# A change to a kernel

A Trainium2 kernel in Tile. Each change is traced through the code before it is run; then its result is given, and at the end why.

## The inputs

From the reference program:

~~~python
D_MODEL = 1024
BATCH = 1
SEQ = 1024
DEPTH = 1
GRID_W = 64
CTX_LEN = 256
N_DIR = 2
RET_HEADS = 4
RET_DK = 128
RET_DV = 128
RET_WIDTH = RET_HEADS * RET_DV
RET_CHUNK = 128
RWKV_HEADS = 8
RWKV_N = 64
RWKV_WIDTH = RWKV_HEADS * RWKV_N
DECAY_LORA = 32
AAA_LORA = 32
GATE_LORA = 96
D_FF = 2816
N_MOD = 9
ROPE_BASE = 10000.0
NORM_EPS = 1e-6
RET_GN_EPS = 1e-5
RWKV_GN_EPS = 64e-5
IN_SPLITS = (RET_WIDTH, 2 * RET_WIDTH, 3 * RET_WIDTH, 4 * RET_WIDTH,
             4 * RET_WIDTH + RWKV_WIDTH, 4 * RET_WIDTH + 2 * RWKV_WIDTH, 4 * RET_WIDTH + 3 * RWKV_WIDTH,
             4 * RET_WIDTH + 3 * RWKV_WIDTH + D_MODEL)
IN_WIDTH = 4 * RET_WIDTH + 3 * RWKV_WIDTH + 2 * D_MODEL
kernel_name = 'hybrid_retention_rwkv7_macaron_dit'
_first_inputs = setup_inputs
_narrow_inputs = setup_inputs
~~~

The reference program's inputs, by name, type and shape:

~~~text
x: float32 [1, 1024, 1024]
c: float32 [1, 1024]
ctx: float32 [1, 256, 1024]
c_ctx: float32 [1024]
w_mod: float32 [1, 1024, 9216]
b_mod: float32 [1, 9216]
g_ffn1: float32 [1, 1024]
ffn1_w_gate: float32 [1, 1024, 2816]
ffn1_w_up: float32 [1, 1024, 2816]
ffn1_w_down: float32 [1, 2816, 1024]
g_mix: float32 [1, 1024]
w_in: float32 [1, 1024, 5632]
ret_decay_logit: float32 [1, 2, 4]
w_ret_o: float32 [1, 512, 1024]
rwkv_mu_rkv: float32 [1, 3, 512]
rwkv_mu_x: float32 [1, 3, 1024]
rwkv_w0: float32 [1, 2, 512]
rwkv_w1: float32 [1, 2, 1024, 32]
rwkv_w2: float32 [1, 2, 32, 512]
rwkv_a0: float32 [1, 2, 512]
rwkv_a1: float32 [1, 2, 1024, 32]
rwkv_a2: float32 [1, 2, 32, 512]
rwkv_g1: float32 [1, 1024, 96]
rwkv_g2: float32 [1, 96, 512]
rwkv_k_k: float32 [1, 512]
rwkv_k_a: float32 [1, 512]
rwkv_r_k: float32 [1, 8, 64]
rwkv_ln_w: float32 [1, 512]
rwkv_ln_b: float32 [1, 512]
w_rwkv_o: float32 [1, 512, 1024]
w_out: float32 [1, 1024, 1024]
g_ffn2: float32 [1, 1024]
ffn2_w_gate: float32 [1, 1024, 2816]
ffn2_w_up: float32 [1, 1024, 2816]
ffn2_w_down: float32 [1, 2816, 1024]
g_final: float32 [1024]
~~~

## The kernel

This version passes the check below. Parts that the changes do not touch are left out, as marked.

~~~python
import math
from contextlib import ExitStack
import numpy as np
import concourse.bass as bass
import concourse.tile as tile
from concourse import mybir
from concourse.masks import make_identity
from concourse._compat import with_exitstack
F32 = mybir.dt.float32
F32R = mybir.dt.float32r
AF = mybir.ActivationFunctionType
ALU = mybir.AluOpType
PSUM = bass.MemoryType.PSUM
P = 128
D = 1024
KT = 8
TL = 1024
# ... lines 18 to 23 left out
class Kern:
# ... lines 25 to 42 left out
    def unit(self, src, shape=1):
# ... lines 44 to 47 left out
        for i in range(self.parts):
# ... lines 49 to 53 left out
            s = slice(i * n, (i + 1) * n)
            nc.scalar.activation(hi[:, s], raw, AF.Copy)
# ... lines 56 to 59 left out
    def mm3(self, ps, w, ws, x, xs, start, stop, full=None):
        mm = self.nc.tensor.matmul
        xs = (full, xs) if full else xs
        mm(ps, w[0][:, ws], x[0][xs], start=start, stop=False)
        mm(ps, w[0][:, ws], x[1][xs], start=False, stop=False)
        mm(ps, w[1][:, ws], x[0][xs], start=False, stop=stop)
    def proj(self, ps, w, u, n):
        for k in range(KT):
            self.mm3(ps, w, slice(k * P, (k + 1) * P), u, (slice(None), k, slice(0, n)), k == 0, k == KT - 1)
    def bcast_rows(self, r, nb, pp, tag="nps"):
        rb = pp.tile([P, 512], F32, tag=tag, name="nrb")[:, :nb * P]
        for j in range(nb):
            self.nc.tensor.matmul(rb[:, j * P:(j + 1) * P], r[:, j:j + 1].to_broadcast([P, P]), self.ident, start=True, stop=True)
# ... lines 73 to 86 left out
        ps = pp.tile([P, 512], F32, tag=tag, name="nps")
# ... lines 88 to 93 left out
    def modulate(self, h, u, c0, n, rb, sc, sh, pool, nt=4):
        nc = self.nc
        for k in range(KT):
# ... lines 97 to 99 left out
            if k % 2:
                nc.scalar.activation(t, t, AF.Identity, bias=sh[:, k:k + 1])
                nc.scalar.activation(hi, t, AF.Copy)
                nc.gpsimd.tensor_tensor(out=lo, in0=t, in1=hi.bitcast(F32), op=ALU.subtract)
            else:
                nc.scalar.activation(hi, t, AF.Identity, bias=sh[:, k:k + 1])
                nc.vector.scalar_tensor_tensor(out=lo, in0=t, scalar=sh[:, k:k + 1], in1=hi.bitcast(F32), op0=ALU.add, op1=ALU.subtract)
    def columns(self, names, pool, pp, eng, tag):
# ... lines 108 to 111 left out
        for nm, n in names:
            ap = self.a[nm]
# ... lines 114 to 117 left out
        ps = pp.tile([P, 512], F32, tag="tp", name="vps")
        nc.tensor.transpose(ps[:, :rows], t[:rows, :], self.ident[:rows, :rows])
        v = self.keep.tile([P, rows], F32, tag=tag, name=tag)
        nc.vector.tensor_copy(out=v, in_=ps[:, :rows])
        r = 0
        for nm, n in names:
            self.vec[nm] = v[:, r:r + n]
            r += n
    def mod_first(self, pool, pm, pp, between):
        nc = self.nc
        ps = [pm.tile([P, 512], F32, tag="modr%d" % j, name="modr%d" % j) for j in range(4)]
# ... lines 129 to 136 left out
        for j in range(4):
# ... lines 138 to 140 left out
            else:
                nc.scalar.activation(to, ps[j][:2, :], AF.Copy)
        pt = pp.tile([P, 512], F32, tag="tp", name="modt")
        for m in range(16):
            nc.tensor.transpose(pt[:, 2 * m:2 * m + 2], rows[m // 8][:, m % 8 * P:m % 8 * P + P], self.ident[:2, :2])
        return self.mod_out(0, pt, 2), self.mod_out(1, pt[:, 16:], 2)
    def mod_out(self, ch, ps, nv):
        nc = self.nc
        out = []
        for v in range(nv):
            o = self.keep.tile([P, 8], F32, tag="mod%d_%d" % (ch, v), name="mod%d_%d" % (ch, v))
            nc.vector.tensor_tensor(out=o, in0=ps[:, v:v + 2 * 8:2], in1=self.vec["b_mod"][:, ch * 8:(ch + 1) * 8], op=ALU.add)
            out.append(o)
        return out
    def mod_dve(self, ch, nv, pool, pp, tag):
        nc = self.nc
        st = {}
        def piece(hf):
            if hf == 0:
                st["ps"] = pp.tile([P, 512], F32, tag=tag, name="modps")
            ps = st["ps"]
# ... lines 162 to 179 left out
    def scale_of(self, g, m, name):
        o = self.keep.tile([P, 8], F32, tag=name, name=name)
        self.nc.vector.scalar_tensor_tensor(out=o, in0=m, scalar=1.0, in1=g, op0=ALU.add, op1=ALU.mult)
        return o
    def ffn(self, ctx, u, h, groups, wg, wu, wd, gates, G, extra=(), done=None, cut=512, two=False, **where):
        nc, tc = self.nc, self.tc
        hp = ctx.enter_context(tc.tile_pool(name="hid", bufs=G + 1, **where))
# ... lines 187 to 191 left out
        def hidden(g_, u_, grp):
# ... lines 193 to 201 left out
            nc.scalar.activation(hh, s, AF.Copy)
# ... lines 203 to 205 left out
        def down(fs, grp, o=0, w=None):
            c0, n, v = grp
            w = w or n
            for m in range(KT):
                ps = pd.tile([P, 512], F32, tag="psd", name="psd")[:, :w]
                for i, (wd_, hid) in enumerate(fs):
                    self.mm3(ps, wd_, slice(m * P, (m + 1) * P), hid, slice(o, o + w), i == 0, i == len(fs) - 1, full=slice(None))
# ... lines 213 to 232 left out
        after = []
# ... lines 234 to 255 left out
    def start(self, ctx, h, u):
# ... lines 257 to 262 left out
        self.cs = self.keep.tile([P, KT, 2], F32, tag="cs", name="cs")
        nc.scalar.activation(self.cs[:, :, 0], self.vec["c"], AF.Silu)
        nc.scalar.activation(self.cs[:, :, 1], self.vec["c_ctx"], AF.Silu)
        ssq = {c0: sp.tile([P, 4], F32, tag="ssq%d" % c0, name="ssq", bufs=1)[:, :n // P] for c0, n, v in GROUPS}
        def tokens(c0, j):
# ... lines 268 to 273 left out
            for half in range(2):
                ps = pp.tile([P, 512], F32, tag="tp", name="xps")
                for k in range(4):
                    kk = half * 4 + k
                    nc.tensor.transpose(ps[:, k * P:(k + 1) * P], xt[:, kk * P:(kk + 1) * P], self.ident)
                to, of = h[:, half * 4:half * 4 + 4, tb * P:(tb + 1) * P], ps.rearrange("p (k t) -> p k t", k=4)
                if half:
                    nc.vector.tensor_copy(out=to, in_=of)
                else:
                    nc.scalar.activation(to, of, AF.Copy)
# ... lines 284 to 291 left out
        scs = [self.scale_of(self.vec["g_ffn1"], m1[v], "sc1_%d" % v) for v in range(2)]
# ... lines 293 to 297 left out
        self.columns([("rwkv_mu_rkv", 12), ("rwkv_mu_x", 24), ("rwkv_w0", 8), ("rwkv_a0", 8), ("rwkv_k_k", 4), ("rwkv_k_a", 4),
                   ("rwkv_r_k", 4), ("rwkv_ln_w", 4), ("rwkv_ln_b", 4)], sp, pp, nc.scalar, "vec1")
    def ffn1(self, ctx, h, u, done):
        nc, tc, a = self.nc, self.tc, self.a
        gates, now = [], []
        sx = ctx.enter_context(ExitStack())
        def pools(name, bufs):
            now[:] = [sx.enter_context(tc.tile_pool(name=name, bufs=bufs, side="right")), sx.enter_context(tc.tile_pool(name=name + "p", bufs=1, space=PSUM, side="right"))]
        def swap():
            sx.close()
            pools("n2", 1)
        pools("modp", 3)
        def gate1():
            for p in self.mod_dve(2, 2, *now, "mps"):
                p()
            for v in range(2):
                g = self.keep.tile([P, 8], F32, tag="g1_%d" % v, name="g1_%d" % v)
                nc.vector.tensor_scalar(out=g, in0=self.mods[2][v], scalar1=0.5, scalar2=None, op0=ALU.mult)
                gates.append(g)
        side = [gate1]
        for ch in range(3, 9):
            side += self.mod_dve(ch, 2 if ch < 5 else 1, *now, "mps")
        side.append(swap)
        self.ffn(ctx, u, h, GROUPS, a["ffn1_w_gate"][0], a["ffn1_w_up"][0], a["ffn1_w_down"][0], lambda: gates, 1, side, lambda c0, n: done(*now, c0, n), two=True)
LAT = ((0, 512), (512, 512))
ALL = ((0, 512), (512, 512), (1024, 256))
TURN = (ALL[0], ALL[2], ALL[1])
# ... lines 325 to 330 stand in the diff
        self.dram = {}
    def scratch(self, ctx):
        pool = ctx.enter_context(self.tc.tile_pool(name="dram", bufs=1, space=bass.MemoryType.DRAM))
        for nm, shape in (("h", [P, KT, TL]), ("r", [4, P, TL]), ("k", [4, P, T]), ("v", [4, P, T]), ("kk", [4, P, T]), ("wah", [P, T]), ("wal", [P, T]), ("na0", [4, P, T]), ("na1", [4, P, T]), ("td0", [4, P, T]), ("td1", [4, P, T]),
                          ("g", [4, P, TL]), ("q", [4, P, TL]), ("rk", [4, P, T]), ("rv", [4, P, T]), ("sg", [4, P, TL]),
                          ("gret", [KT, P, TL]), ("grw", [KT, P, TL])):
            self.dram[nm] = pool.tile(shape, F32, tag=nm, name="d_" + nm)
        for i in range(2):
            self.dram["u", i] = pool.tile([P, KT, T], F32, tag="u%d" % i, name="d_u%d" % i)
        for p in range(8):
            for nm, shape in (("bv", [4, P, P]), ("y", [P, 512]), ("rw", [4, P, P])):
                self.dram[nm, p] = pool.tile(shape, F32, tag=nm + str(p), name="d_" + nm + str(p))
    def split(self, hi, lo, src, eng=None):
        nc = self.nc
        nc.scalar.activation(hi, src, AF.Copy)
        (eng or nc.vector).tensor_tensor(out=lo, in0=src, in1=hi.bitcast(F32), op=ALU.subtract)
    def zero_pads(self, pad):
        nc = self.nc
        nc.gpsimd.memset(pad[:, 0:1], 0.0)
        nc.gpsimd.memset(pad[:, TL + 1:TL + 3], 0.0)
        nc.gpsimd.memset(pad[:, PADW - 1:PADW], 0.0)
    def lora(self, u, pool, pp, pk):
        nc, K, a = self.nc, self.K, self.a
        late = []
        mx = K.vec["rwkv_mu_x"]
        for part in range(2):
# ... lines 357 to 359 left out
            if part == 0:
                for z in range(2):
                    for i, nm in enumerate(("rwkv_w1", "rwkv_a1")):
                        c0 = i * 64 + z * 32
                        nc.sync.dma_start(out=raw[:, :, c0:c0 + 32], in_=a[nm][0, z].rearrange("(k p) c -> p k c", p=P))
# ... lines 365 to 375 left out
            for w, nm in ((wa, "a"), (wb, "b")):
# ... lines 377 to 380 left out
            def pr(ps, w, c0, n):
                for k in range(KT):
                    us = (slice(None), k, slice(0, n))
                    nc.tensor.matmul(ps, w[0][:, k], u[c0][0][us], start=k == 0, stop=False)
                    nc.tensor.matmul(ps, w[0][:, k], u[c0][1][us], start=False, stop=False)
                    nc.tensor.matmul(ps, w[1][:, k], u[c0][0][us], start=False, stop=k == KT - 1)
            if part == 0:
                w2 = self.lora_weights(pool)
            pad = pool.tile([P, PADW], F32, tag="pad", name="lpad")[:ncol]
            self.zero_pads(pad)
            for c0, n in groups:
                ps = pp.tile([P, 512], F32, tag="mm", name="lps")[:ncol, :n]
                pr(ps, sp[1], c0, n)
                nc.scalar.activation(pad[:, pcol(c0):pcol(c0) + n], ps, AF.Copy)
# ... lines 395 to 399 left out
            for c0, n in groups:
                ps = pp.tile([P, 512], F32, tag="mm", name="lps")[:ncol, :n]
# ... lines 402 to 404 left out
                nc.vector.tensor_tensor(out=t, in0=pad[:, q0 - 1:q0 - 1 + n], in1=pad[:, q0 + 1:q0 + 1 + n], op=ALU.add)
                nc.vector.tensor_tensor(out=t, in0=t, in1=ps, op=ALU.add)
                if part == 0:
                    nc.scalar.activation(t[:64], t[:64], AF.Tanh)
# ... lines 409 to 417 left out
                def out(c0=c0, n=n, th=th, tl=tl):
                    for hp in range(4):
                        ps = pk.tile([P, 512], F32, tag="kk", name="gps")
                        hs = slice(hp * P, (hp + 1) * P)
# ... lines 422 to 424 left out
                        nc.scalar.activation(o, ps, AF.Copy)
# ... lines 426 to 428 left out
    def lora_weights(self, pool):
        nc, v = self.nc, self.K.vec
        w2 = pool.tile([96, 4, 512], F32R, tag="l2w", name="l2w", bufs=1)
        for q in range(4):
            src = self.a["rwkv_w2" if q < 2 else "rwkv_a2"][0, q % 2]
            raw = pool.tile([P, 512], F32, tag="lt", name="l2r")[:96]
            for b in range(3):
                nc.sync.dma_start(out=raw[32 * b:32 * b + 32], in_=src)
            nc.scalar.activation(w2[:, q], raw, AF.Copy)
            nc.gpsimd.tensor_tensor(out=w2[64:, q], in0=raw[64:], in1=w2[64:, q].bitcast(F32), op=ALU.subtract)
        self.hw0 = pool.tile([P, 16], F32, tag="hw0", name="hw0", bufs=1)
        for j, nm in enumerate(("rwkv_w0", "rwkv_a0")):
            nc.vector.tensor_scalar(out=self.hw0[:, 8 * j:8 * j + 8], in0=v[nm], scalar1=0.5, scalar2=None, op0=ALU.mult)
        self.turns = ["lraw", "lwa", "lwb"]
        return w2
    def lora_out(self, c0, n, w2, pool, pk):
        nc = self.nc
        st = {}
        def piece(q):
            if q == 0:
                st["x"] = pool.tile([96, 4, 512], F32R, tag="l2x", name="l2x", bufs=1)[:, :, :n]
                for b, s in enumerate("hlh"):
                    src = self.dram["wa" + s].rearrange("(q p) t -> p q t", p=32)[:, :, c0:c0 + n]
                    nc.sync.dma_start(out=st["x"][32 * b:32 * b + 32].bitcast(F32), in_=src)
            dst = self.dram[("td", "na")[q // 2] + str(q % 2)]
            for h0 in (0, 2):
                self.turns = self.turns[1:] + self.turns[:1]
                o = pool.tile([P, KT, P], F32, tag=self.turns[0], name="l2o", bufs=1).rearrange("p k c -> p (k c)").rearrange("p (h t) -> p h t", h=2)[:, :, :n]
                for j in range(2):
# ... lines 458 to 464 stand in the diff
        return [lambda q=q: piece(q) for q in range(4)]
    def rkv(self, u, pool, pp, pk):
        nc, K, a = self.nc, self.K, self.a
        mu = K.vec["rwkv_mu_rkv"]
        om = K.keep.tile([P, 12], F32, tag="om", name="om")
        nc.vector.tensor_scalar(out=om, in0=mu, scalar1=-1.0, scalar2=1.0, op0=ALU.mult, op1=ALU.add)
        hm = K.keep.tile([P, 12], F32, tag="hm", name="hm")
        nc.vector.tensor_scalar(out=hm, in0=mu, scalar1=0.5, scalar2=None, op0=ALU.mult)
        late = []
        def heads(j, nm, hps):
            groups = LAT if j == 0 else ALL
            ws = [K.cols(a["w_in"][0], 2048 + 512 * j + hp * P) for hp in hps]
            pads = [pool.tile([P, PADW], F32, tag="pad", name="rpad") for hp in hps]
            for pad in pads:
                self.zero_pads(pad)
            for c0, n in groups:
                for w, pad in zip(ws, pads):
                    ps = pp.tile([P, 512], F32, tag="mm", name="rps")[:, :n]
                    K.proj(ps, w, u[c0], n)
                    nc.scalar.activation(pad[:, pcol(c0):pcol(c0) + n], ps, AF.Copy)
                    for x in late[:1 + (len(late) > 99)]:
                        late.remove(x)
                        x()
            for hp, pad in zip(hps, pads):
                s = pool.tile([P, T], F32, tag="rs", name="rs", bufs=3)
                c = j * 4 + hp
# ... lines 491 to 499 stand in the diff
        for hps in (0, 1), (2, 3):
            heads(1, "k", hps)
        late += self.lora(u, pool, pp, pk)
        for j, nm in ((2, "v"), (0, "r")):
            for hp in range(4):
                heads(j, nm, (hp,))
        for x in late:
            x()
    def unit_keys(self, hp, k, pool, pp):
        nc, K = self.nc, self.K
        kc = K.vec["rwkv_k_k"][:, hp:hp + 1]
        for c0, n in ALL:
            ks = k[:, c0:c0 + n]
            sq, x, y = (pool.tile([P, 512], F32, tag="kk%d" % i, name="kk%d" % i, bufs=1)[:, :n] for i in range(3))
            nc.scalar.activation(sq, ks, AF.Square, scale=kc)
            ps = pp.tile([P, 512], F32, tag="kk", name="kkps")[:, :n]
            nc.tensor.matmul(ps, self.cst["blk"], sq, start=True, stop=True)
            nc.vector.tensor_scalar(out=x, in0=ps, scalar1=1e-24, scalar2=None, op0=ALU.max)
            nc.scalar.activation(sq, x, AF.Sqrt)
            nc.vector.reciprocal(out=y, in_=sq)
            nc.vector.tensor_tensor(out=sq, in0=y, in1=y, op=ALU.mult)
            nc.vector.tensor_tensor(out=x, in0=sq, in1=x, op=ALU.mult)
            nc.vector.tensor_scalar(out=x, in0=x, scalar1=-0.5, scalar2=1.5, op0=ALU.mult, op1=ALU.add)
# ... lines 523 to 534 left out
        ps = pp.tile([P, 512], F32, tag="f", name="fps")[:, :n]
        self.K.proj(ps, self.K.cols(self.a["w_in"][0], col), u, n)
        return ps
    def qkvg(self, u, pool, pp):
        nc, a = self.nc, self.a
        for c0, n, u in self.groups(TURN, u, True):
            lat = c0 < TL
            if lat:
# ... lines 543 to 546 left out
            for hd in range(4):
                for i, nm in enumerate(("q", "rk", "rv", "sg")):
                    if i in (0, 3) and not lat:
# ... lines 550 to 552 left out
                    if i == 3:
                        nc.scalar.activation(t, ps, AF.Tanh, scale=0.5)
                        nc.vector.scalar_tensor_tensor(out=t, in0=t, scalar=1.0, in1=ps, op0=ALU.add, op1=ALU.mult)
                    else:
                        nc.scalar.activation(t, ps, AF.Copy)
                    if i < 2 and lat:
# ... lines 559 to 565 left out
                    nc.sync.dma_start(out=self.dram[nm][hd, :, c0:c0 + n], in_=t)
    def gates(self, u, pool, pp):
        for c0, n, u in self.groups(LAT[::-1], u, True):
            for m0, nm in ((3584, "gret"), (4608, "grw")):
                for m in range(8):
                    ps = self.block(u, n, m0 + m * P, pp)
                    g = pool.tile([P, 512], F32, tag="gs", name="gs")
                    self.nc.scalar.activation(g, ps, AF.Tanh, scale=0.5)
                    self.nc.sync.dma_start(out=self.dram[nm][m, :, c0:c0 + n], in_=g)
def host_consts():
# ... lines 576 to 593 left out
    for z in range(2):
        ta, tr = (t if z == 0 else 63 - t), t
        ja, jr = (j if z == 0 else 63 - j), j
        for e in range(2):
            A, R = slice(ab(e), ab(e) + 64), slice(64 - ab(e), 128 - ab(e))
            for rows, js in ((A, ja), (R, jr)):
                msk[rows, z, e, A] = (js < ta) if z == 0 else (js > ta)
                msk[rows, z, e, R] = (js <= tr) if z == 0 else (js > tr)
    return {"cos": cos, "sin": sin, "idx": idx, "dqe": np.ascontiguousarray(dqe), "dif": dif, "tri": tri, "blk": blk, "msk": msk}
C = 64
def ab(c):
    return 0 if c % 2 else 64
CE = math.exp(-0.5)
PAIRS = ([8, 9] + list(range(8)), [9, 8] + list(range(7, -1, -1)))
class Rwkv(Mixer):
    def consts_b(self, keep):
        nc, K, a, cst = self.nc, self.K, self.a, self.cst
        v = K.vec
        self.ka2 = keep.tile([P, 8], F32, tag="ka2", name="ka2")
        nc.vector.tensor_scalar(out=self.ka2[:, 0:4], in0=v["rwkv_k_a"], scalar1=-1.0, scalar2=None, op0=ALU.mult)
        nc.vector.tensor_scalar(out=self.ka2[:, 4:8], in0=v["rwkv_k_a"], scalar1=-1.0, scalar2=1.0, op0=ALU.mult, op1=ALU.add)
        self.cc = keep.tile([P, 2], F32, tag="cc", name="cc")
        nc.vector.memset(self.cc[:, 0:1], -0.5 * CE)
        nc.vector.memset(self.cc[:, 1:2], 0.5 * CE)
        self.one = keep.tile([P, 8, 65], F32, tag="one", name="one")
        nc.vector.memset(self.one, 0.0)
        nc.vector.memset(self.one[:, :, 0:1], 1.0)
        self.S = [keep.tile([P, 4, P], F32, tag="S%d" % z, name="S%d" % z) for z in range(2)]
        for z in range(2):
            nc.vector.memset(self.S[z], 0.0)
    def prep(self, s, z, ring, tmp, pp):
        nc, K = self.nc, self.K
        TT = nc.vector.tensor_tensor
        p = PAIRS[z][s]
        lat, t0 = p < 8, p * P
        v4 = lambda x: x.rearrange("p h (c t) -> p h c t", t=C)
        d = {}
        for nm in ("r", "k", "v", "kk")[0 if lat else 1:]:
            d[nm] = tmp.tile([P, 4, P], F32, tag="in_" + nm, name="in_" + nm)
            nc.sync.dma_start(out=d[nm], in_=self.dram[nm][:, :, t0:t0 + P].rearrange("h p t -> p h t"))
        w = tmp.tile([P, 8, 65], F32, tag="w", name="w", bufs=2)
        wi = tmp.tile([P, 8, 65], F32, tag="wi", name="wi", bufs=2)
        ta = tmp.tile([P, 4, P], F32, tag="ta", name="ta", bufs=2)
        m = tmp.tile([P, 4, P], F32, tag="m", name="m", bufs=2)
        for x, nm in ((m, "td"), (ta, "na")):
            nc.sync.dma_start(out=x, in_=self.dram[nm + str(z)][:, :, t0:t0 + P].rearrange("h p t -> p h t"))
        pad, o = (0, 1) if z == 0 else (64, 0)
        th = m.rearrange("p h (c t) -> p (h c) t", t=C)
        one = self.one.rearrange("p c t -> p (c t)")
        rev = (lambda x: x) if z == 0 else (lambda x: x[:, ::-1])
        for x, sgn in ((w, 0), (wi, 1)):
            nc.gpsimd.memset(x[:, :, pad:pad + 1], 0.0)
            nc.scalar.activation(x[:, :, o:o + C], th, AF.Exp, scale=(0.5 if sgn else -0.5) * CE, bias=self.cc[:, sgn:sgn + 1])
            x = rev(x.rearrange("p c t -> p (c t)"))
            nc.vector.tensor_tensor_scan(x, x, one, 0.0, op0=ALU.mult, op1=ALU.add)
        pr, pi = (x.rearrange("p (h c) t -> p h c t", c=2) for x in (w, wi))
        inc, exc = (1, 0) if z == 0 else (0, 1)
        ar = ring.tile([P, 4, 4, C], F32, tag="ar", name="ar")
        bk = tmp.tile([P, 4, 4, C], F32, tag="bk", name="bk")
        pc = ring.tile([P, 8], F32, tag="pc", name="pc")
        nc.gpsimd.tensor_copy(out=pc, in_=w[:, :, 64 if z == 0 else 0])
        turn = (lambda x: x) if z == 0 else (lambda x: x[:, :, :, ::-1])
        TT(out=turn(ar[:, :, 1:3]), in0=v4(d["kk"]), in1=pr[:, :, :, exc:exc + C], op=ALU.mult)
        if lat:
            ri = inc if z == 0 else exc
            nc.gpsimd.tensor_tensor(out=ar[:, :, 0::3], in0=v4(d["r"]), in1=pr[:, :, :, ri:ri + C], op=ALU.mult)
        for hp in range(4):
            nc.scalar.activation(m[:, hp], ta[:, hp], AF.Identity, scale=self.ka2[:, hp:hp + 1], bias=self.ka2[:, 4 + hp:5 + hp])
        TT(out=m, in0=m, in1=d["k"], op=ALU.mult)
        TT(out=bk[:, :, 0::3], in0=v4(m), in1=pi[:, :, :, inc:inc + C], op=ALU.mult)
        TT(out=ta, in0=ta, in1=d["kk"], op=ALU.mult)
        TT(out=turn(bk[:, :, 1:3]), in0=v4(ta), in1=pi[:, :, :, inc:inc + C], op=ALU.mult)
        ar = ar.rearrange("p h f t -> p h (f t)").rearrange("p h (c x) -> p h c x", x=P)
        bk = bk.rearrange("p h f t -> p h (f t)").rearrange("p h (c x) -> p h c x", x=P)
        g = ring.tile([P, 2, 4, 2, P], F32, tag="g", name="g")
        for h0 in range(0, 4, 2):
            pss = [pp.tile([P, 2, 2, P], F32, tag="mm", name="gps") for h in range(2)]
            for j in range(2):
                for e in range(2):
                    xs = slice(0, P) if lat else slice(ab(e), ab(e) + C)
                    for h in range(2):
                        r = slice(64 * h, 64 * h + 64)
                        nc.tensor.matmul(pss[h][:, j, e, xs], bk[r, h0 + j, e], ar[r, h0 + j, e, xs], start=True, stop=True)
            for h in range(2):
                if lat:
                    TT(out=g[:, :, h0:h0 + 2, h].rearrange("p e j x -> p j e x"), in0=pss[h], in1=self.cst["msk"][:, z].unsqueeze(1).to_broadcast([P, 2, 2, P]), op=ALU.mult)
                else:
                    for e in range(2):
                        xs = slice(ab(e), ab(e) + C)
                        TT(out=g[:, e, h0:h0 + 2, h, xs], in0=pss[h][:, :, e, xs], in1=self.cst["msk"][:, z, e:e + 1, xs].to_broadcast([P, 2, C]), op=ALU.mult)
        if z == 0 and lat:
            x = d["r"]
            for hp in range(4):
                nc.vector.scalar_tensor_tensor(out=x[:, hp], in0=m[:, hp], scalar=K.vec["rwkv_r_k"][:, hp:hp + 1], in1=x[:, hp], op0=ALU.mult, op1=ALU.mult)
# ... lines 688 to 694 stand in the diff
        for h0 in range(0, 4, 2):
            ps = pp.tile([P, 2, 2, P], F32, tag="mm", name="btps")
            for j in range(2):
                for e in range(2):
                    nc.tensor.transpose(ps[:, j, e], bk[:, h0 + j, e], K.ident)
            nc.scalar.activation(bt[:, h0:h0 + 2], ps, AF.Copy)
        wv = ring.tile([P, 4, 2, P], F32, tag="wv", name="wv")
        ps = pp.tile([P, 4, P], F32, tag="mm", name="vtps")
        for hp in range(4):
            nc.tensor.transpose(ps[:, hp], d["v"][:, hp], K.ident)
        for e in range(2):
            r = slice(64 * e, 64 * e + 64)
            nc.scalar.activation(wv[r, :, e], ps[r], AF.Copy)
        return {"p": p, "ar": ar, "g": g, "bt": bt, "wv": wv, "pc": pc}
    def inverse(self, g, eng, tmp):
        nc = self.nc
        d0, d1 = (self.scr.tile([2, 2, 8, 32, 32], F32, tag="scr%d" % i, name="scr%d" % i) for i in range(2))
        n = tmp.tile([P, 32, 32], F32, tag="invn", name="invn", bufs=2)
        x = tmp.tile([P, 8, 32], F32, tag="invx", name="invx", bufs=2)
        t = tmp.tile([P, 72], F32, tag="invt", name="invt", bufs=2)
        ef = [(e, f, slice(ab(e) + 32 * f, ab(e) + 32 * f + 32)) for e in range(2) for f in range(2)]
        blk = lambda e, r: g[r, e, :, :, r].rearrange("i a b t -> i (a b) t")
        for e, f, r in ef:
            nc.sync.dma_start(out=d0[f, e].rearrange("q i t -> i q t"), in_=blk(e, r))
        nc.sync.dma_start(out=n, in_=d0.rearrange("f e q i t -> (f e q) (i t)").unsqueeze(0).to_broadcast([4, 32, 1024]))
        for j in range(4):
            nc.scalar.activation(x[32 * j:32 * j + 32], n[32 * j:32 * j + 32, j::4], AF.Copy)
        for i in range(1, 31):
            w, m = 31 - i, (i + 3) // 4
            tv = t[:, :m * w].rearrange("q (r c) -> q r c", c=w)
            eng.tensor_tensor(out=tv, in0=x[:, :m, i:i + 1].to_broadcast([P, m, w]), in1=n[:, i:i + 1, i + 1:].to_broadcast([P, m, w]), op=ALU.mult)
            eng.tensor_tensor(out=x[:, :m, i + 1:], in0=x[:, :m, i + 1:], in1=tv, op=ALU.add)
        for j in range(4):
            r = slice(32 * j, 32 * j + 32)
            eng.memset(x[r].rearrange("q k t -> q (k t)")[:, j::36], 1.0)
            nc.sync.dma_start(out=d1[:, :, :, j::4].rearrange("f e q k t -> (f e q) k t"), in_=x[r])
        for e, f, r in ef:
            nc.sync.dma_start(out=blk(e, r), in_=d1[f, e].rearrange("q i t -> i q t"))
# ... lines 733 to 789 stand in the diff
        t0 = p * P
        b3 = [P, 8, 64]
        y3 = y.rearrange("p (h v) -> p h v", v=64)
        mu = tmp.tile([P, 8], F32, tag="ymu", name="ymu")
        nc.vector.tensor_reduce(out=mu, in_=y3, axis=mybir.AxisListType.X, op=ALU.add)
        nc.vector.tensor_scalar(out=mu, in0=mu, scalar1=1.0 / 64, scalar2=None, op0=ALU.mult)
        nc.vector.tensor_tensor(out=y3, in0=y3, in1=mu.unsqueeze(2).to_broadcast(b3), op=ALU.subtract)
        sq = tmp.tile(b3, F32, tag="ysq", name="ysq", bufs=2)
        nc.scalar.activation(sq, y3, AF.Square)
        var = tmp.tile([P, 8], F32, tag="yvar", name="yvar")
        nc.vector.tensor_reduce(out=var, in_=sq, axis=mybir.AxisListType.X, op=ALU.add)
        nc.vector.tensor_scalar(out=var, in0=var, scalar1=1.0 / 64, scalar2=64e-5, op0=ALU.mult, op1=ALU.add)
        rs = K.rsqrt(tmp, var, 8, "yr")
        nc.vector.tensor_tensor(out=y3, in0=y3, in1=rs.unsqueeze(2).to_broadcast(b3), op=ALU.mult)
        ps = pp.tile([P, 4, P], F32, tag="us", name="ytps")
        for hp in range(4):
# ... lines 806 to 812 stand in the diff
            nc.gpsimd.tensor_tensor(out=o, in0=o, in1=x, op=op)
        nc.scalar.dma_start(out=self.dram["rw", p].rearrange("h p t -> p h t"), in_=o)
    def recurrences(self, ctx):
        nc, tc = self.nc, self.tc
        pool = lambda nm, bufs, **k: ctx.enter_context(tc.tile_pool(name=nm, bufs=bufs, **k))
        tmp, ring, ct = pool("btmp", 1), pool("bring", 4), pool("bct", 2)
        self.scr = pool("bscr", 2, space=bass.MemoryType.DRAM)
        pp, pc = pool("bpp", 2, space=PSUM, side="right"), pool("bpc", 2, space=PSUM)
        items = [(s, z) for s in range(10) for z in range(2)]
        un, seen = {}, set()
        def ready(i):
            s, z = items[i]
            un[i] = self.prep(s, z, ring, tmp, pp)
            self.inverse(un[i]["g"], nc.vector, tmp)
        for i in range(3):
            ready(i)
        late, joined = [], set()
        def join(i):
            if i in un and i not in joined:
                joined.add(i)
                self.join(un[i]["g"], tmp, pc)
        for s in range(10):
            old, ys, late, runs = late, [], [], []
            for z in range(2):
# ... lines 837 to 843 left out
                runs.append(self.chain(u, z, y, p not in seen, s == 9, ct, pc))
                join(2 * s + z)
                next(runs[z])
            for p, y in old:
                self.readout(p, y, ct, pc)
# ... lines 849 to 862 left out
        for p, y in late:
            self.readout(p, y, ct, pc)
    def fill(self, u, pf):
        rpool = lambda ctx, nm, bufs: ctx.enter_context(self.tc.tile_pool(name=nm, bufs=bufs, side="right"))
# ... lines 867 to 870 left out
    def retentions(self, ctx, ro, pp):
        rt, rl = (ctx.enter_context(self.tc.tile_pool(name=nm, bufs=1, side="right")) for nm in ("rtmp", "rload"))
# ... lines 873 to 880 left out
    def gammas(self, keep):
        nc, a = self.nc, self.a
        x = keep.tile([P, 8], F32, tag="gx", name="gx")
        nc.scalar.dma_start(out=x, in_=a["ret_decay_logit"][0].rearrange("z h -> (z h)").unsqueeze(0).to_broadcast([P, 8]))
        t = [keep.tile([P, 8], F32, tag="gt%d" % i, name="gt%d" % i) for i in range(5)]
# ... lines 886 to 896 left out
        lg = keep.tile([P, 8], F32, tag="lg", name="lg")
        nc.vector.scalar_tensor_tensor(out=lg, in0=x, scalar=0.0, in1=t[2], op0=ALU.min, op1=ALU.subtract)
        self.dchunk = keep.tile([P, 8], F32, tag="dchunk", name="dchunk")
        nc.scalar.activation(self.dchunk, lg, AF.Exp, scale=128.0)
        ks = 128 ** -0.5
        idx = keep.tile(list(a["cst_idx"].shape), F32, tag="c_idx", name="c_idx")
        nc.scalar.dma_start(out=idx, in_=a["cst_idx"])
        self.dk = keep.tile([P, 8], F32, tag="dk", name="dk")
        for z in range(2):
            nc.scalar.activation(self.dk[:, 4 * z:4 * z + 4], lg[:, 4 * z:4 * z + 4], AF.Exp, scale=idx[:, z:z + 1])
        nc.vector.tensor_scalar(out=self.dk, in0=self.dk, scalar1=ks, scalar2=None, op0=ALU.mult)
        self.lg = lg
    def masks(self, hd, keep, cst):
        nc, lg = self.nc, self.lg
        dq = []
        for z in range(2):
            d = keep.tile([P, P], F32, tag="dq%d" % z, name="dq%d" % z)
            nc.scalar.activation(d, cst["dqe"][:, z], AF.Exp, scale=lg[:, 4 * z + hd:4 * z + hd + 1])
            dq.append(d)
        ms = [keep.tile([P, P], F32, tag="gm%d" % z, name="gm%d" % z) for z in range(2)]
        for z in range(2):
            nc.scalar.activation(ms[z], cst["dif"][:, z], AF.Exp, scale=lg[:, 4 * z + hd:4 * z + hd + 1])
# ... lines 919 to 921 left out
    def retention(self, hd, ro, cst, pool, load, pp):
        nc, K = self.nc, self.K
        four = lambda nm: pp.tile([P, 4, P], F32, tag="f", name=nm)
# ... lines 925 to 928 left out
        for x, nm in ((k, "rk"), (q, "q")):
            nc.sync.dma_start(out=x, in_=self.dram[nm][hd])
        blocks = [(b0, min(4, 10 - b0)) for b0 in range(0, 10, 4)]
        vh = load.tile([P, 10, P], F32, tag="rv", name="rv", bufs=2)
        for b0, nb in blocks:
            ps = four("vps")
            for j in range(nb):
                nc.tensor.transpose(ps[:, j], vt[:, b0 + j], K.ident)
            nc.scalar.activation(vh[:, b0:b0 + nb], ps[:, :nb], AF.Copy)
        kt = [load.tile([P, 10, P], F32, tag="rkt", name="rkt", bufs=2) for z in range(2)]
        for b0, nb in blocks:
            ps = four("ktps")
            for j in range(nb):
                nc.tensor.transpose(ps[:, j], k[:, (b0 + j) * P:(b0 + j + 1) * P], K.ident)
            for z in range(2):
                nc.scalar.activation(kt[z][:, b0:b0 + nb], ps[:, :nb], AF.Copy, scale=self.dk[:, 4 * z + hd:4 * z + hd + 1])
        yield
        st = [pool.tile([P, 8, P], F32, tag="rst%d" % z, name="rst%d" % z) for z in range(2)]
        for z, seq in enumerate(([8, 9] + list(range(7)), [9, 8] + list(range(7, 0, -1)))):
            cur = None
            for s0 in range(0, 9, 4):
                ps = four("stps")
                for j, c in enumerate(seq[s0:s0 + 4]):
                    nc.tensor.matmul(ps[:, j], kt[z][:, c], vh[:, c], start=True, stop=True)
                for j in range(min(4, 9 - s0)):
# ... lines 954 to 957 left out
                    else:
                        dst = st[z][:, (s - 1) if z == 0 else (8 - s)]
# ... lines 960 to 964 left out
        for c0 in (0, 4):
            ps = four("scps")
# ... lines 967 to 969 left out
            nc.vector.tensor_tensor(out=pm[c0], in0=ps, in1=gm.unsqueeze(1).to_broadcast([P, 4, P]), op=ALU.mult)
# ... lines 971 to 973 left out
        for c0 in (0, 4):
            qd = [pool.tile([P, 4, P], F32, tag="rqd%d" % z, name="rqd", bufs=1) for z in range(2)]
            for z, eng in ((0, nc.vector), (1, nc.gpsimd)):
                eng.tensor_tensor(out=qd[z], in0=q4(c0), in1=dq[z].unsqueeze(1).to_broadcast([P, 4, P]), op=ALU.mult)
            py = four("yps")
            for j in range(4):
                for z in range(2):
                    nc.tensor.matmul(py[:, j], qd[z][:, j], st[z][:, c0 + j], start=z == 0, stop=False)
                nc.tensor.matmul(py[:, j], pm[c0][:, j], vh[:, c0 + j], start=False, stop=True)
            nc.scalar.activation(yt[:, c0:c0 + 4], py, AF.Copy)
# ... lines 984 to 992 left out
        rs = K.rsqrt(pool, ve, 8, "rr")
        nc.vector.tensor_scalar(out=rs, in0=rs, scalar1=0.5, scalar2=None, op0=ALU.mult)
        for c0 in (0, 4):
            ps = four("ytps")
            for j in range(4):
                c = c0 + j
                nc.vector.tensor_scalar(out=yt[:, c], in0=yt[:, c], scalar1=mv[:, c, 0:1], scalar2=rs[:, c:c + 1], op0=ALU.subtract, op1=ALU.mult)
                nc.tensor.transpose(ps[:, j], yt[:, c], K.ident)
            cs = slice(c0 * P, (c0 + 4) * P)
            nc.vector.tensor_tensor(out=sg[:, cs], in0=sg[:, cs], in1=ps.rearrange("p c t -> p (c t)"), op=ALU.mult)
            self.split(ro[0][:, hd, cs], ro[1][:, hd, cs], sg[:, cs])
class Rest(Rwkv):
    def heads(self, big, nm):
        return big.tile([P, 4, TL], F32R, tag="h", name=nm + "h"), big.tile([P, 4, TL], F32R, tag="l", name=nm + "l")
# ... lines 1007 to 1013 left out
    def heads_out(self, x, wo, gate, pool, pp, out):
        nc, K = self.nc, self.K
        for m in range(KT):
            if m % 2 == 0:
                w = K.unit(self.a[wo][0][:, m * P:(m + 2) * P].rearrange("(k p) c -> p k c", p=P), 4)
            for c0, n in LAT:
                gt = pool.tile([P, 512], F32, tag="gt", name=gate)
                nc.sync.dma_start(out=gt, in_=self.dram[gate][m, :, c0:c0 + n])
                ps = pp.tile([P, 512], F32, tag="mm", name="rwps")
                for k in range(4):
                    o = k * 256 + m % 2 * P
                    K.mm3(ps, w, slice(o, o + P), x, (slice(None), k, slice(c0, c0 + n)), k == 0, k == 3)
# ... lines 1026 to 1032 left out
    def merge_ret(self, x, h, u, pool, pp):
        nc = self.nc
        def out(m, c0, n, gt, ps):
# ... lines 1036 to 1038 left out
            nc.scalar.activation(hi, gt, AF.Copy, scale=0.5)
            nc.vector.scalar_tensor_tensor(out=lo, in0=gt, scalar=0.5, in1=hi.bitcast(F32), op0=ALU.mult, op1=ALU.subtract)
        self.heads_out(x, "w_ret_o", "gret", pool, pp, out)
    def residual(self, u, h, pp, done):
        nc, K = self.nc, self.K
        for ms in ((0, 1), (2, 3, 4), (5, 6, 7)):
            ws = [(m, K.cols(self.a["w_out"][0], m * P)) for m in ms]
            for c0, n in LAT:
                for m, w in ws:
                    hs = h[:, m, c0:c0 + n]
                    nc.sync.dma_start(out=hs, in_=self.dram["h"][:, m, c0:c0 + n])
                    ps = pp.tile([P, 512], F32, tag="mm", name="ops")
# ... lines 1051 to 1054 left out
    def final(self, h, out, c0, n, pool, pn, pp, gf):
        nc, K = self.nc, self.K
        nb = n // P
        r = K.inv_rms(K.sum_squares(h, c0, n, pool, pn), nb, pool)
        for b in range(nb):
            o = pool.tile([P, 2, 512], F32, tag="o", name="o", bufs=2)
            t0 = c0 + b * P
            for half in range(2):
                ps = pp.tile([P, 512], F32, tag="gu", name="fps")
                for j in range(4):
                    nc.tensor.transpose(ps[:, j * P:(j + 1) * P], h[:, half * 4 + j, t0:t0 + P], K.ident)
# ... lines 1066 to 1068 left out
def tile_kernel(ctx, tc, a, out):
    nc = tc.nc
    K = Kern(tc, a)
    K.mods, K.vec = {}, {}
# ... lines 1073 to 1076 left out
    K.keep = ctx.enter_context(tc.tile_pool(name="keep", bufs=1))
    K.keep.tile([P, 56], F32, tag="even", name="even")
    K.ident = K.keep.tile([P, P], F32, tag="ident", name="ident")
    make_identity(nc, K.ident)
    K.ones = K.keep.tile([P, 2], F32, tag="ones", name="ones")
# ... lines 1082 to 1087 left out
    right = lambda ctx, nm: ctx.enter_context(tc.tile_pool(name=nm, bufs=1, side="right"))
    left = lambda ctx, nm, bufs=1: ctx.enter_context(tc.tile_pool(name=nm, bufs=bufs))
    banks = lambda ctx, nm, bufs, **k: ctx.enter_context(tc.tile_pool(name=nm, bufs=bufs, space=PSUM, **k))
# ... lines 1091 to 1101 left out
    def mixer_in(pool, pp, c0, n):
# ... lines 1103 to 1106 left out
        if c0 != 512:
            K.sc2 = K.scale_of(K.vec["g_mix"], K.mods[4][v], "sc2_%d" % v)
# ... lines 1109 to 1133 left out
    s1, s2, sw, rs = ExitStack(), ExitStack(), ExitStack(), ExitStack()
# ... lines 1135 to 1138 left out
    pool = right(rs, "u")
    u = {c0: hl(pool, c0, n, str(c0)) for c0, n in LAT}
    h = right(rs, "h").tile([P, KT, TL], F32, tag="h", name="h")
    K.wpools(sw, 2, 3, side="right")
# ... lines 1143 to 1149 left out
    w2, (K.wraw, K.wspl) = (K.wraw, K.wspl), w1
    n3, n3p = left(s3, "n3"), banks(s3, "n3p", 2, side="right")
    sc = K.scale_of(K.vec["g_ffn2"], K.mods[7][0], "sc3")
    g2 = K.keep.tile([P, 8], F32, tag="g2", name="g2")
    nc.vector.tensor_scalar(out=g2, in0=K.mods[8][0], scalar1=0.5, scalar2=None, op0=ALU.mult)
    M.residual(u, h, pp, lambda c0, n: K.modulate(h, u[c0], c0, n, K.norm_rows(h, c0, n, n3, n3p), sc, K.mods[6][0], n3, 3))
    K.wraw, K.wspl = w2
# ... lines 1157 to 1159 left out
    with ExitStack() as s:
        fp, pn = left(s, "ftmp"), banks(s, "fpp", 1)
        gf = fp.tile([P, D], F32, tag="gf", name="gf")
        nc.scalar.dma_start(out=gf, in_=a["g_final"].unsqueeze(0).to_broadcast([P, D]))
# ... lines 1164 to 1166 left out
    rs.close()
_INS = ["x", "c", "ctx", "c_ctx", "w_mod", "b_mod", "g_ffn1", "ffn1_w_gate", "ffn1_w_up", "ffn1_w_down", "g_mix", "w_in",
        "ret_decay_logit", "w_ret_o", "rwkv_mu_rkv", "rwkv_mu_x", "rwkv_w0", "rwkv_w1", "rwkv_w2", "rwkv_a0", "rwkv_a1",
        "rwkv_a2", "rwkv_g1", "rwkv_g2", "rwkv_k_k", "rwkv_k_a", "rwkv_r_k", "rwkv_ln_w", "rwkv_ln_b", "w_rwkv_o", "w_out",
# ... lines 1171 to 1191 left out
~~~

## The check

Each version is built for the chip and then run in the instruction-level simulator with its race detector on. The run must end, and the outputs must be finite and agree with the reference within bounds. A version can fail by a data race, a semaphore race, a deadlock, NaN or inf, wrong values, a read of memory that it has not written, or a refusal by the build. The simulator fills memory that was never written with NaN and refuses most reads of bytes that still belong to an earlier tile. Tile gives a tile its slot at its first write; tiles of one tag take their slots in the order in which the code first writes them, while other ready work may be reordered; a deadlock over slots is found when the kernel is built.

## Change 1, to the kernel above

~~~diff
--- before.py
+++ after.py
@@ -325,6 +325,9 @@
 PADW = 1284
 def pcol(c0):
     return c0 + 1 if c0 < TL else c0 + 3
+def turned(x, hp):
+    x = x.rearrange("p (b c t) -> p b c t", c=2, t=64)
+    return x[:, :, ::-1] if hp % 2 else x
 class Mixer:
     def __init__(self, K, cst):
         self.K, self.nc, self.tc, self.a, self.cst = K, K.nc, K.tc, K.a, cst
@@ -458,7 +461,7 @@
                     hp = h0 + j
                     ps = pk.tile([P, 512], F32, tag="l2", name="l2ps", bufs=2)[:, :n]
                     nc.tensor.matmul(ps, w2[:, q, hp * P:(hp + 1) * P], st["x"][:, q], start=True, stop=True)
-                    nc.scalar.activation(o[:, j], ps, AF.Tanh, scale=0.5, bias=self.hw0[:, 4 * q + hp:4 * q + hp + 1])
+                    nc.scalar.activation(turned(o[:, j], hp), turned(ps, 0), AF.Tanh, scale=0.5, bias=self.hw0[:, 4 * q + hp:4 * q + hp + 1])
                 if q > 1:
                     nc.vector.tensor_scalar(out=o, in0=o, scalar1=-0.5, scalar2=-0.5, op0=ALU.mult, op1=ALU.add)
                 nc.sync.dma_start(out=dst[h0:h0 + 2, :, c0:c0 + n].rearrange("h p t -> p h t"), in_=o)
@@ -491,9 +494,12 @@
                 for t0, n in ((0, TL), (TL, TC))[:1 if j == 0 else 2]:
                     o = pcol(t0)
                     sv, pv = s[:, t0:t0 + n], pad[:, o:o + n]
-                    nc.vector.tensor_tensor(out=sv, in0=pad[:, o - 1:o - 1 + n], in1=pad[:, o + 1:o + 1 + n], op=ALU.add)
+                    s4 = turned(sv, 0)
+                    nc.vector.tensor_tensor(out=s4, in0=turned(pad[:, o - 1:o - 1 + n], hp), in1=turned(pad[:, o + 1:o + 1 + n], hp), op=ALU.add)
                     nc.scalar.activation(pv, pv, AF.Copy, scale=om[:, c:c + 1])
-                    nc.vector.scalar_tensor_tensor(out=sv, in0=sv, scalar=hm[:, c:c + 1], in1=pv, op0=ALU.mult, op1=ALU.add)
+                    p4 = turned(pv, hp)
+                    for x, y in [(sv, pv)] if hp % 2 == 0 else [(s4[:, :, i], p4[:, :, i]) for i in range(2)]:
+                        nc.vector.scalar_tensor_tensor(out=x, in0=x, scalar=hm[:, c:c + 1], in1=y, op0=ALU.mult, op1=ALU.add)
                     nc.sync.dma_start(out=self.dram[nm][hp, :, t0:t0 + n], in_=sv)
                 if j == 1:
                     late.insert(0, lambda hp=hp, s=s: self.unit_keys(hp, s, pool, pk))
@@ -688,7 +694,8 @@
             ps = pp.tile([P, 4, P], F32, tag="mm", name="bops")
             for hp in range(4):
                 nc.tensor.matmul(ps[:, hp], self.cst["blk"], x[:, hp], start=True, stop=True)
-            TT(out=x, in0=d["v"], in1=ps, op=ALU.mult)
+            for hp in range(4):
+                TT(out=turned(x[:, hp], hp), in0=turned(d["v"][:, hp], 0), in1=turned(ps[:, hp], 0), op=ALU.mult)
             nc.sync.dma_start(out=self.dram["bv", p].rearrange("h p t -> p h t"), in_=x)
         nc.gpsimd.tensor_tensor(out=bk.rearrange("p h c x -> p (h c) x"), in0=bk.rearrange("p h c x -> p (h c) x"), in1=pc.unsqueeze(2).to_broadcast([P, 8, P]), op=ALU.mult)
         bt = ring.tile([P, 4, 2, P], F32, tag="bt", name="bt")
@@ -733,57 +740,73 @@
     def join(self, g, tmp, pq):
         nc, K = self.nc, self.K
         tt = tmp.tile([P, 8, 32], F32, tag="tt", name="tt")
-        for e in range(2):
-            of, os = ab(e), ab(e) + 32
-            rf, rs = slice(of, of + 32), slice(os, os + 32)
-            gb = lambda r, q, c: g[r, e, q // 2, q % 2, c]
-            pst, psh, psx = (pq.tile([P, 8, 32], F32, tag="us", name=nm) for nm in ("tps", "hps", "xps"))
-            for q in range(8):
-                nc.tensor.matmul(pst[rf, q], gb(rf, q, rf), K.ident[rf, rf], start=True, stop=True, tile_position=(of, of))
+        ers = [(e, ab(e), ab(e) + 32, slice(ab(e), ab(e) + 32), slice(ab(e) + 32, ab(e) + 64)) for e in range(2)]
+        gb = lambda e, r, q, c: g[r, e, q // 2, q % 2, c]
+        pst = pq.tile([P, 8, 32], F32, tag="us", name="tps")
+        for q in range(8):
+            for e, of, os, rf, rs in ers:
+                nc.tensor.matmul(pst[rf, q], gb(e, rf, q, rf), K.ident[rf, rf], start=True, stop=True, tile_position=(of, of))
+        for e, of, os, rf, rs in ers:
             nc.scalar.activation(tt[rf], pst[rf], AF.Copy)
-            for q in range(8):
-                nc.tensor.matmul(psh[rs, q], gb(rf, q, rs), tt[rf, q], start=True, stop=True, tile_position=(of, os))
+        psh = pq.tile([P, 8, 32], F32, tag="us", name="hps")
+        for q in range(8):
+            for e, of, os, rf, rs in ers:
+                nc.tensor.matmul(psh[rs, q], gb(e, rf, q, rs), tt[rf, q], start=True, stop=True, tile_position=(of, os))
+        for e, of, os, rf, rs in ers:
             nc.scalar.activation(tt[rs], psh[rs], AF.Copy)
-            for q in range(8):
-                nc.tensor.matmul(psx[rf, q], tt[rs, q], gb(rs, q, rs), start=True, stop=True, tile_position=(os, of))
+        psx = pq.tile([P, 8, 32], F32, tag="us", name="xps")
+        for q in range(8):
+            for e, of, os, rf, rs in ers:
+                nc.tensor.matmul(psx[rf, q], tt[rs, q], gb(e, rs, q, rs), start=True, stop=True, tile_position=(os, of))
+        for e, of, os, rf, rs in ers:
             nc.vector.tensor_copy(out=g[rf, e, :, :, rs].rearrange("p a b t -> p (a b) t"), in_=psx[rf])
     def chain(self, un, z, y, first, last, tmp, ps_):
         nc = self.nc
         p, ar, g, bt, wv, pc = (un[k] for k in ("p", "ar", "g", "bt", "wv", "pc"))
         mm = nc.tensor.matmul
         hc = [slice(64 * h, 64 * h + 64) for h in range(2)]
-        every = [(hp, h) for hp in range(4) for h in range(2)]
+        every, other = [(hp, h) for hp in range(4) for h in range(2)], [(hp, h) for h in range(2) for hp in range(4)]
         lat, S = p < 8, self.S[z]
-        f4 = lambda x: x.rearrange("p h v -> p (h v)")
+        four = lambda x: x.rearrange("p (a b) v -> p a b v", b=2)
         for e in (0, 1) if z == 0 else (1, 0):
-            A, R = slice(ab(e), ab(e) + 64), slice(64 - ab(e), 128 - ab(e))
+            c = [e ^ (hp & 1) for hp in range(4)]
+            A, R = [slice(ab(x), ab(x) + 64) for x in c], [slice(64 - ab(x), 128 - ab(x)) for x in c]
             q = ps_.tile([P, 4, P], F32, tag="q", name="q")
-            qr, ac = (slice(0, P), slice(0, P)) if lat else (A, A)
             for hp in range(4):
-                mm(q[qr, hp], ar[:, hp, e, ac], S[:, hp], start=hp == 0, stop=False)
-            for hp, h in every:
-                mm(q[A, hp, hc[h]], g[R, e, hp, h, A], wv[R, hp, e, hc[h]], start=False, stop=(hp, h) == (3, 1))
+                mm(q[A[hp], hp], ar[:, hp, c[hp], A[hp]], S[:, hp], start=hp < 2, stop=False)
+            for hp, h in other:
+                mm(q[A[hp], hp, hc[h]], g[R[hp], c[hp], hp, h, A[hp]], wv[R[hp], hp, c[hp], hc[h]], start=False, stop=hp > 1 and h == 1)
             qa = tmp.tile([P, 4, P], F32, tag="qa", name="qa")
-            nc.scalar.activation(qa[A], q[A], AF.Copy)
+            for i in range(2):
+                nc.scalar.activation(qa[A[i], i::2], q[A[i], i::2], AF.Copy)
             us = ps_.tile([P, 4, P], F32, tag="us", name="u")
-            for hp, h in every:
-                mm(us[A, hp, hc[h]], g[A, e, hp, h, A], qa[A, hp, hc[h]], start=True, stop=True)
-            nc.scalar.activation(wv[A, :, e], us[A], AF.Copy)
+            for hp, h in other:
+                mm(us[A[hp], hp, hc[h]], g[A[hp], c[hp], hp, h, A[hp]], qa[A[hp], hp, hc[h]], start=True, stop=True)
+            if lat:
+                for hp in range(4):
+                    mm(q[R[hp], hp], ar[:, hp, c[hp], R[hp]], S[:, hp], start=hp < 2, stop=False)
+            for i in range(2):
+                nc.scalar.activation(wv[A[i], i::2, c[i]], us[A[i], i::2], AF.Copy)
             if not (last and e == 1 - z):
                 st = us.rearrange("p h v -> p (h v)")[:, :256].rearrange("p (h v) -> p h v", h=4)
                 for hp, h in every:
-                    mm(st[hc[h], hp], bt[:, hp, e, hc[h]], wv[:, hp, e, hc[h]], start=True, stop=True)
-                for h in range(2):
-                    nc.gpsimd.tensor_tensor(out=S[hc[h], :, hc[h]], in0=S[hc[h], :, hc[h]], in1=pc[hc[h], e::2].unsqueeze(2).to_broadcast([64, 4, 64]), op=ALU.mult)
-                for h in range(2):
-                    nc.vector.tensor_tensor(out=S[hc[h], :, hc[h]], in0=S[hc[h], :, hc[h]], in1=st[hc[h]], op=ALU.add)
+                    mm(st[hc[h], hp], bt[:, hp, c[hp], hc[h]], wv[:, hp, c[hp], hc[h]], start=True, stop=True)
+                p4 = pc.rearrange("p (a x) -> p a x", x=4)
+                p4 = (p4[:, :, 0::3] if e == 0 else p4[:, :, 1:3]).unsqueeze(3).to_broadcast([P, 2, 2, 64])
+                for r in hc:
+                    nc.gpsimd.tensor_tensor(out=four(S[r, :, r]), in0=four(S[r, :, r]), in1=p4[r], op=ALU.mult)
+                for r in hc:
+                    nc.vector.tensor_tensor(out=S[r, :, r], in0=S[r, :, r], in1=st[r], op=ALU.add)
             if lat:
-                for hp, h in every:
-                    mm(q[R, hp, hc[h]], g[:, e, hp, h, R], wv[:, hp, e, hc[h]], start=False, stop=(hp, h) == (3, 1))
-                if first:
-                    nc.scalar.activation(y[R], f4(q[R]), AF.Copy)
-                else:
-                    nc.vector.tensor_tensor(out=y[R], in0=y[R], in1=f4(q[R]), op=ALU.add)
+                for hp, h in other:
+                    mm(q[R[hp], hp, hc[h]], g[:, c[hp], hp, h, R[hp]], wv[:, hp, c[hp], hc[h]], start=False, stop=hp > 1 and h == 1)
+                y4 = y.rearrange("p (h v) -> p h v", h=4)
+                for i in range(2):
+                    yo, qo = y4[R[i], i::2], q[R[i], i::2]
+                    if first:
+                        nc.scalar.activation(yo, qo, AF.Copy)
+                    else:
+                        nc.vector.tensor_tensor(out=yo, in0=yo, in1=qo, op=ALU.add)
             yield
     def readout(self, p, y, tmp, pp):
         nc, K = self.nc, self.K
@@ -806,7 +829,7 @@
             nc.tensor.transpose(ps[:, hp], y[:, hp * P:(hp + 1) * P], K.ident)
         o = sq.rearrange("p a b -> p (a b)").rearrange("p (a b) -> p a b", a=4)
         for hp in range(4):
-            nc.vector.tensor_scalar(out=o[:, hp], in0=ps[:, hp], scalar1=K.vec["rwkv_ln_w"][:, hp:hp + 1], scalar2=K.vec["rwkv_ln_b"][:, hp:hp + 1], op0=ALU.mult, op1=ALU.add)
+            nc.vector.tensor_scalar(out=turned(o[:, hp], 0), in0=turned(ps[:, hp], hp), scalar1=K.vec["rwkv_ln_w"][:, hp:hp + 1], scalar2=K.vec["rwkv_ln_b"][:, hp:hp + 1], op0=ALU.mult, op1=ALU.add)
         x = y.rearrange("p (h t) -> p h t", h=4)
         for src, op in ((self.dram["bv", p], ALU.add), (self.dram["g"][:, :, t0:t0 + P], ALU.mult)):
             nc.scalar.dma_start(out=x, in_=src.rearrange("h p t -> p h t"))
~~~

### Trace

1. The hunks, in order.
- `turned(x, hp)`: views columns as (b, 2, 64) and swaps the two 64-token chunks for odd `hp`.
- `lora_out`: Tanh writes `o[:, j]` turned, feeding DRAM `td0/1`, `na0/1`.
- `heads`: `s` (tag `rs`) is built from turned `pad` views, feeding DRAM `r`, `k`, `v` and `unit_keys`.
- `prep`: the bonus product is written per head into turned `x`, then DRAM `bv`.
- `join`: three `us` PSUM tiles now serve both `e`, interleaved.
- `chain`: slot `c[hp] = e ^ (hp & 1)`, per-head `A` and `R`, new start/stop flags on `q`, a separate `q[R]` state matmul, new `pc` view.
- `readout`: turned read of `ytps`.

2. Is the swap applied to every input of `prep`? For odd `hp`, `s4` receives both shifted `pad` views turned, so slot 0 of block b holds the neighbour sums of tokens 128b+64 to 128b+127. `p4[:, :, 0]` holds the same tokens. `n` is 1024, 512 or 256, all multiples of 128. `r`, `k`, `v` come from `heads`, and `td`, `na` use `hp = h0 + j`. `unit_keys` reads the swapped `s` and its printed part works per token; its store (lines 523 to 534) is left out. All printed inputs agree.

3. Is `prep` local to a slot? The scan restarts in each 65-wide group, since `x` is 0 at the pad and `one` is 1 at one end of the group. `turn` reverses only the last dimension, `msk` is indexed by slot, and `wv[r, :, e]` takes partitions 64e onward. `inverse` and `join` also index by slot. No printed line there depends on time order between slots.

4. Operand shapes. The turned views have three free dimensions with a step of -64 in a middle one. The kernel already has three free dimensions with a negative step (`turn(ar[:, :, 1:3])`) on VectorE only. New, among others, are the ScalarE output with step -64 and the VectorE PSUM read in `readout`. Both take partitions from dim 0, stay inside their 128-column block and are 4-byte. Each VectorE instruction has at most one PSUM input. The odd-head `scalar_tensor_tensor` is split into two free dimensions. `four(S[r, :, r])` and `p4[r]` are SBUF with shape [64, 2, 2, 64] on the same partitions, so GpSimd touches no PSUM.

5. `chain` indices, z=0, e=0: `c = [0,1,0,1]`, `ab(0)=64`, `ab(1)=0`, so `A = [64:128, 0:64, 64:128, 0:64]` and `R` is the complement. Head 1 in slot 1 holds the earlier chunk, which is the one due. At e=1, `c = [1,0,1,0]` and everything mirrors. For z=1 the order (1, 0) gives odd heads slot 0, the later chunk, first. `pc` has index 2·hp+c: e=0 needs 0, 3, 4, 7, and `0::3` of each four gives these; e=1 needs 1, 2, 5, 6, given by `1:3`. The skip test `last and e == 1 - z` stays in time order.

6. Written-bits on `q` (4×128 fp32, one 2 KiB bank). The Trainium skill, "PSUM — Partial Sum Buffer", states that a first matmul clears bits over the bank only on the quadrants it writes. At e=0: hp=0 starts on quadrants 2,3; hp=1 starts on 0,1; hp=2 and hp=3 find clear bits on columns 256:384 and 384:512 and overwrite. The eight `other` matmuls accumulate, with stops at (2,1) and (3,1), the last on each half. Does the second `start=hp < 2` destroy a live sum? `q[R[0], 0]` clears quadrants 0,1, where heads 1 and 3 are finished and already copied by `nc.scalar.activation(qa[A[i], i::2], q[A[i], i::2], AF.Copy)`; Tile orders that same-bank pair of engines. hp=1 clears 2,3 without touching hp=0's new bits. The closing `q[R[hp], hp, hc[h]]` matmuls add onto set bits, so both sums come out whole.

7. Reads of unwritten bytes? `qa[A[hp], hp]` is the region that the copy with i = hp%2 wrote. `us[A[i], i::2]` is covered by both `h`. `wv[:, hp, c[hp]]` has its `R` rows from `prep` and its `A` rows from the new copy before `st` reads it. For context pairs only the `A` columns of `ar` and `g` exist, and only `ar[:, hp, c, A]` and `g[.., A]` are read, the `R` reads sitting under `if lat`. The `q[R]` state matmul stands before the `S` update, so it sees the old state. `y4[R[i], i::2]` over two trips covers both halves of all four heads.

8. Undoing the swap. Odd heads of `y` have token halves swapped across partitions in both directions alike. Mean and variance are per partition and head. After the transpose, `turned(ps[:, hp], hp)` restores token order. `bv` is restored by `out=turned(x[:, hp], hp)`, whose inputs are `d["v"]` and `ps`, so nothing overlaps in place. DRAM `g` is added unturned, and its writer is left out and unchanged.

9. Slots in `join`. Tag `us` has 2 buffers. `pst` and `psh` take them, and `psx` needs the slot of `pst`, freed by the two copies written before it. Three tiles replace six. `tt` is split by partition: e=0 uses 64:128, e=1 uses 0:64, which leaves no shared bytes and no cycle.

10. Do different row tiles now write one bank? They do, with queue order only between them. In `join`: `pst` has tile (64,64) to quadrant 2 and (0,0) to quadrant 0; `psh` has (64,96) and (0,32); `psx` has (96,64) and (32,0). In `chain`: `q` has rows 0:64 to quadrants 2,3 and rows 64:128 to 0,1; `us` has rows 64:128 to 2,3 and rows 0:64 to 0,1. The Trainium skill, "PSUM — Partial Sum Buffer", carries two statements: the AWS guide forbids different row tiles on one bank at once, while the measured collision between row tiles is on one bank × quadrant, which is also the unit of its guarding rule. In every pair listed each quadrant is written by one row tile only, so the measured condition is not met. The broader vendor wording is met, and that warning stays open. The other matmuls into `q` and `st` use all 128 rows, overlapping either tile's rows.

11. Weighing. Indices, flags, first writes and slots close in steps 2 to 9. The one open risk is step 10, a PSUM bank conflict if row tiles are held apart per whole bank; a refusal of the new negative-step operands ranks below it. The riskiest access is the interleaved `mm(q[A[hp], hp, hc[h]], g[R[hp], ...])`, and the line `A, R = [slice(ab(x), ab(x) + 64) for x in c], [...]` closes it by tying each row tile to its own two quadrants. The version is expected to pass, with a data race as the main alternative.

Verdict before the run: it passes the check (chance of passing: 60 in 100).

### Result

The version passed the check. It also gave the right result on a Trainium2 chip.

## Why change 1 passed

A near version failed with a data race:

~~~text
PsumBankConflict: PSUM bank conflict (core 0): PE WRITE(q_10673) and the earlier PE WRITE(q_10673) both use PSUM bank 2, partitions 64-95, and nothing orders them: the earlier instruction is PE instruction #6129 and engine PE is only synchronized with PE instructions through #6085. PSUM collision: two Tensor Engine matmuls from different row tiles (stationary operands at SBUF partitions 0 and 64, tiling mode 64x64) write the same PSUM bank quadrant (partitions 64-127 and 64-127) without ordering. The PE array runs different row tiles of one tiling mode concurrently; on trn2 this is NRT error 1004 (PSUM_COLLISION) at 4 or more fp32 columns per matmul and silently wrong sums at 1-2 columns.
[cut]
~~~

From that version to this one:

~~~diff
--- before.py
+++ after.py
@@ -625,5 +625,5 @@
         nc.vector.memset(self.one, 0.0)
         nc.vector.memset(self.one[:, :, 0:1], 1.0)
-        self.S = [keep.tile([P, 4, 64], F32, tag="S%d" % z, name="S%d" % z) for z in range(2)]
+        self.S = [keep.tile([P, 4, P], F32, tag="S%d" % z, name="S%d" % z) for z in range(2)]
         for z in range(2):
             nc.vector.memset(self.S[z], 0.0)
@@ -773,18 +773,17 @@
             A, R = [slice(ab(x), ab(x) + 64) for x in c], [slice(64 - ab(x), 128 - ab(x)) for x in c]
             q = ps_.tile([P, 4, P], F32, tag="q", name="q")
-            for hp, h in every:
-                qr = slice(0, P) if lat else A[hp]
-                mm(q[qr, hp, hc[h]], ar[hc[h], hp, c[hp], qr], S[hc[h], hp], start=h == 0 and hp < (1 if lat else 2), stop=False)
+            for hp in range(4):
+                mm(q[A[hp], hp], ar[:, hp, c[hp], A[hp]], S[:, hp], start=hp < 2, stop=False)
             for hp, h in other:
                 mm(q[A[hp], hp, hc[h]], g[R[hp], c[hp], hp, h, A[hp]], wv[R[hp], hp, c[hp], hc[h]], start=False, stop=hp > 1 and h == 1)
             qa = tmp.tile([P, 4, P], F32, tag="qa", name="qa")
-            if lat:
-                nc.scalar.activation(qa, q, AF.Copy)
-            else:
-                for i in range(2):
-                    nc.scalar.activation(qa[A[i], i::2], q[A[i], i::2], AF.Copy)
+            for i in range(2):
+                nc.scalar.activation(qa[A[i], i::2], q[A[i], i::2], AF.Copy)
             us = ps_.tile([P, 4, P], F32, tag="us", name="u")
             for hp, h in other:
                 mm(us[A[hp], hp, hc[h]], g[A[hp], c[hp], hp, h, A[hp]], qa[A[hp], hp, hc[h]], start=True, stop=True)
+            if lat:
+                for hp in range(4):
+                    mm(q[R[hp], hp], ar[:, hp, c[hp], R[hp]], S[:, hp], start=hp < 2, stop=False)
             for i in range(2):
                 nc.scalar.activation(wv[A[i], i::2, c[i]], us[A[i], i::2], AF.Copy)
@@ -795,6 +794,8 @@
                 p4 = pc.rearrange("p (a x) -> p a x", x=4)
                 p4 = (p4[:, :, 0::3] if e == 0 else p4[:, :, 1:3]).unsqueeze(3).to_broadcast([P, 2, 2, 64])
-                nc.gpsimd.tensor_tensor(out=four(S), in0=four(S), in1=p4, op=ALU.mult)
-                nc.vector.tensor_tensor(out=S, in0=S, in1=st, op=ALU.add)
+                for r in hc:
+                    nc.gpsimd.tensor_tensor(out=four(S[r, :, r]), in0=four(S[r, :, r]), in1=p4[r], op=ALU.mult)
+                for r in hc:
+                    nc.vector.tensor_tensor(out=S[r, :, r], in0=S[r, :, r], in1=st[r], op=ALU.add)
             if lat:
                 for hp, h in other:
~~~

The weak place is the bank of `q`, where TensorE writes now alternate between row tiles with queue order only. The rule comes from the message and matches the measured statement in the Trainium skill, "PSUM — Partial Sum Buffer": different row tiles of one tiling mode must not write one bank × quadrant unordered. The AWS guide quoted there forbids the whole bank; the message names the quadrant.

The near version cut the state matmul to 64 rows: `mm(q[qr, hp, hc[h]], ar[hc[h], hp, c[hp], qr], S[hc[h], hp], ...)`. For a context pair `qr = A[hp]`, which is 64:128 for `hp` 0 at `e` 0. There `h` 0 loads from partition 0 and `h` 1 from partition 64, both into partitions 64-127, as the message reports. That is likely the pair; a state matmul against the following `g[R[hp], ...]` matmul also fits. Each writes 64 columns, above the 4 named for error 1004.

This version keeps `S` as `[P, 4, P]`, zeroed and updated only at `S[r, :, r]`, so `mm(q[A[hp], hp], ar[:, hp, c[hp], A[hp]], S[:, hp], ...)` contracts over all 128 rows, as the kernel did before the change. The remaining 64-row matmuls into `q` pair rows `R[hp]` with outputs `A[hp]`, so each quadrant has one 64-row tile.

The trace in hindsight. Step 8 is false in one word: DRAM `g` is multiplied into `o` with `ALU.mult`, not added, and only `bv` is added. This does not change the point that `g` is read unturned. Step 10 decided it: it listed row tile against quadrant for `pst`, `psh`, `psx`, `q` and `us`, and noted that the state matmuls use all 128 rows. It did not name the block-diagonal `S` that allows this. The result settles the two doubts of step 11: the check accepts row tiles on different quadrants of one bank, the build accepts the step of -64, and the chip run gave the right result with both. Step 2 rested on left-out lines for the `unit_keys` store and the value of `TC`; step 8 did so for the writer of DRAM `g`.

To carry over. When a change cuts matmuls to 64 or 32 rows or interleaves them into one PSUM tile, list the stationary start partition and the output quadrants of each, for every branch such as `lat` and not `lat`. Two row tiles of one tiling mode on the same bank × quadrant, with nothing ordering them, collide even on disjoint columns.
